# A change to a kernel

A Trainium2 kernel in raw Bass. Each change is traced through the code before it is run; then its result is given, and at the end why.

## The inputs

From the reference program:

~~~python
D_MODEL = 1024
BATCH = 1
SEQ = 1024
DEPTH = 1
DEC_BATCH = 8
DEC_SEQ = 1
PAST_LEN = 8192
PAGE_SIZE = 128
EPS = 1e-6
Q_BLOCK = 128
MLA_HEADS = 8
MLA_NOPE = 64
MLA_ROPE = 32
MLA_V = 64
Q_LORA = 256
KV_LORA = 128
ROPE_BASE = 10000.0
MLA_SCALE = (MLA_NOPE + MLA_ROPE) ** -0.5
DSA_HEADS = 8
DSA_HEAD_DIM = 64
DSA_SCALE = DSA_HEAD_DIM ** -0.5
IDX_HEADS = 8
IDX_DIM = 64
IDX_TOPK_MAX = 256
REL_BUCKETS = 32
REL_MAX_DIST = 128
N_EXPERTS = 64
TOP_K = 6
N_GROUPS = 8
TOPK_GROUPS = 4
D_EXPERT = 256
D_SHARED = 256
ROUTED_SCALE = 2.5
EXPERT_BLOCK = 128
MLA_OUT = MLA_HEADS * MLA_V
DSA_OUT = DSA_HEADS * DSA_HEAD_DIM
MIX_WIDTH = MLA_OUT + DSA_OUT
IN_SIZES = (Q_LORA, KV_LORA, MLA_ROPE, DSA_OUT, DSA_OUT, DSA_OUT, IDX_HEADS * IDX_DIM, IDX_DIM, IDX_HEADS)
D_IN = Q_LORA + KV_LORA + MLA_ROPE + 3 * DSA_OUT + IDX_HEADS * IDX_DIM + IDX_DIM + IDX_HEADS
kernel_name = 'hymba_mla_dsa_moe_adaln_step'
~~~

The reference program's inputs, by name, type and shape:

~~~text
x_prompt: float32 [1, 1024, 1024]
x_sample: float32 [8, 1, 1024]
cache_mla_latent: float32 [1, 640, 128, 128]
cache_mla_krope: float32 [1, 640, 128, 32]
cache_dsa_k: float32 [1, 640, 128, 8, 64]
cache_dsa_v: float32 [1, 640, 128, 8, 64]
cache_idx_k: float32 [1, 640, 128, 64]
page_table: int32 [8, 64]
c_prompt: float32 [1, 1024]
c_sample: float32 [8, 1024]
rel_bias: float32 [32, 8]
w_ada: float32 [1, 1024, 6144]
b_ada: float32 [1, 6144]
g_attn_norm: float32 [1, 1024]
w_in: float32 [1, 1024, 2536]
g_q_lora: float32 [1, 256]
w_q_up: float32 [1, 256, 768]
g_kv_lora: float32 [1, 128]
w_kv_up: float32 [1, 128, 1024]
g_mla_qn: float32 [1, 64]
g_mla_qr: float32 [1, 32]
g_mla_kn: float32 [1, 64]
g_mla_kr: float32 [1, 32]
g_dsa_q: float32 [1, 64]
g_dsa_k: float32 [1, 64]
w_out: float32 [1, 1024, 1024]
g_ffn_norm: float32 [1, 1024]
w_router: float32 [1, 1024, 64]
b_router: float32 [1, 64]
w_e_gu: float32 [1, 64, 1024, 512]
w_e_down: float32 [1, 64, 256, 1024]
w_s_gu: float32 [1, 1024, 512]
w_s_down: float32 [1, 256, 1024]
~~~

## The kernel

This version passes the check below. Parts that the changes do not touch are left out, as marked.

~~~python
import math
from contextlib import ExitStack
import numpy as np
import concourse.bass as bass
from concourse import mybir
F32 = mybir.dt.float32
I32 = mybir.dt.int32
U32 = mybir.dt.uint32
BF16 = mybir.dt.bfloat16
ALU = mybir.AluOpType
ACT = mybir.ActivationFunctionType
AX = mybir.AxisListType
RMAX = bass.bass_isa.ReduceOp.max
P = 128
D = 1024
KD = D // P
SEQ, NS, PAST, PAGE = 1024, 8, 8192, 128
NT = SEQ // P
NTOK = SEQ + NS
NPG = PAST // PAGE
EPS = 1e-6
H, NOPE, ROPE, VD = 8, 64, 32, 64
QK = NOPE + ROPE
QL, KVL, IDX = 256, 128, 64
MLA_SCALE = QK ** -0.5
DSA_SCALE = 64 ** -0.5
TOPK = 256
NB_REL = 32
NE, TK, NG, TKG, DE = 64, 6, 8, 4, 256
ROUTED_SCALE = 2.5
C_Q, C_KV, C_KR = 0, 256, 384
C_QD, C_KD, C_VD, C_QI, C_KI, C_WI = 416, 928, 1440, 1952, 2464, 2528
D_IN = 2536
NEG = -3.0e38
NC9 = NS + 1
GRP = 64
NQ = -(-(NE + (NTOK * TK - NE) // GRP) // 4)
# ... lines 38 to 46 left out
def shape_constants():
# ... lines 48 to 100 left out
    at, cols, n = {}, [], 0
    for k, v in c.items():
        at[k] = (n, v.shape[1])
# ... lines 104 to 115 left out
def build(nc, T):
    root = ExitStack()
    with root:
        sem_cache = {}
        def sem(name):
            if name not in sem_cache:
                sem_cache[name] = nc.alloc_semaphore(name)
            return sem_cache[name]
        stage_name = [""]
        def alloc(ctx):
            def sb(name, shape, dt=F32):
                return ctx.enter_context(nc.sbuf_tensor(stage_name[0] + name, shape, dt))
            def ps(name, dt=F32):
                return ctx.enter_context(nc.psum_tensor(stage_name[0] + name, [P, 512], dt))
            return sb, ps
        sb, _ = alloc(root)
        K = sb("K", [P, CONST.shape[1]])
        G = {"K": K, "c": lambda k: K[:, CONST_AT[k][0]:CONST_AT[k][0] + CONST_AT[k][1]]}
# ... lines 134 to 137 left out
        G["slot"] = sb("slot", [P, NT + 1, 8], I32)
        G["expert"] = sb("expert", [5, P], I32)
        G["loads"] = sb("loads", [1, 4 * NQ], I32)
        G["nblk"] = sb("nblk", [1, 2], I32)
        G["list"] = sb("list", [P, NBLK + 2], I32)
        G["pages"] = sb("pages", [P, NS // 2], I32)
        G["pagef"] = sb("pagef", [P, NS // 2])
# ... lines 145 to 151 stand in the diff
                weights_in = root.enter_context(ExitStack())
                G["Win"] = alloc(weights_in)[0]("Win", [P, KD, D_IN])
                G["x0"], G["s_x0"] = alloc(weights_in)[0]("x0", [P, D]), nc.alloc_semaphore("x_first")
                G["s_tail"] = nc.alloc_semaphore("in_last_stores")
                G["s_win"] = [nc.alloc_semaphore(f"win{g}") for g in range(len(in_cols()))]
            if st is stage_dispatch:
# ... lines 158 to 160 left out
            if st is stage_out:
                G["z"] = sb("z", [P, NT + 1, D])
            with ExitStack() as ctx:
                st(nc, T, G, sem, *alloc(ctx))
# ... lines 165 to 171 stand in the diff
                nc.clear_and_free_semaphores(G["s_wg"])
            nc.clear_and_free_semaphores(list(sem_cache.values()))
            nc.all_engine_barrier()
            sem_cache.clear()
def serial(eng, s):
    n = [0]
    def link(ins):
        n[0] += 1
        ins.then_inc(s, 1)
        eng.wait_ge(s, n[0])
    return link
def stage_ada(nc, T, G, sem, sb, ps):
# ... lines 184 to 187 left out
    W = [sb(f"Wada{i}", [P, 2048]) for i in range(KD)]
# ... lines 189 to 193 left out
    pt, pg, pm, pb = ps("pt"), ps("pg"), ps("pm"), ps("pb")
    s_k, s_c, s_w, s_b = sem("ada_const"), sem("ada_c"), [sem(f"ada_w{i}") for i in range(KD)], sem("ada_b")
    s_sc, s_cT, s_cTs, s_mm, s_mod, s_z = (sem("ada_" + n) for n in ("silu", "cT", "cTs", "mm", "mod", "z"))
    s_tr, s_gt, s_v = sem("ada_tr"), sem("ada_gt"), sem("ada_v")
    with nc.Block() as block:
        @block.sync
        def _(sp):
            sp.dma_start(K[:, :], T["const"]).then_inc(s_k, 16)
            sp.dma_start(cs[0:NS, :], T["c_sample"]).then_inc(s_c, 16)
            sp.dma_start(cs[NS:NC9, :], T["c_prompt"]).then_inc(s_c, 16)
            sp.dma_start(gr[:, :], T["g_attn_norm"][0].rearrange("(k p) -> k p", p=P)).then_inc(s_c, 16)
            for k in range(KD):
                sp.dma_start(W[k][:, :], T["w_ada"][0, k * P:(k + 1) * P, 0:2048]).then_inc(s_w[k], 16)
                if k == 0:
                    sp.wait_ge(s_z, 1)
                    for j in range(4):
                        sp.dma_start(badd[32 * j:32 * j + NC9, :], T["b_ada"][:, 512 * j:512 * j + 512].to_broadcast([NC9, 512])).then_inc(s_b, 16)
            sp.dma_start(G["x0"][:, :], T["x_prompt"][0, 0:P, :]).then_inc(G["s_x0"], 16)
        @block.scalar
        def _(act):
            act.wait_ge(s_c, 48)
            act.activation(sc[:, :], cs[:, :], ACT.Sigmoid).then_inc(s_sc, 1)
            act.wait_ge(s_w[KD - 2], 16)
            for (a, b), s in zip(in_cols(), G["s_win"]):
                act.dma_start(G["Win"][:, :, a:b], T["w_in"][0, :, a:b].rearrange("(k p) n -> p k n", p=P)).then_inc(s, 16)
        @block.tensor
        def _(pe):
            pe.wait_ge(s_k, 16)
# ... lines 222 to 225 left out
            pe.transpose(pg[:, 0:KD], gr[:, :], c("ident")[0:KD, 0:KD]).then_inc(s_gt, 1)
            pe.wait_ge(s_cTs, 1)
            pe.wait_ge(s_z, 1)
# ... lines 229 to 263 left out
def stage_in(nc, T, G, sem, sb, ps):
# ... lines 265 to 273 left out
    pr = [sb(f"pr{i}", [P, D_IN]) for i in range(3)]
    st, epst = sb("st", [P, 4, NTT]), sb("epst", [P, 1])
# ... lines 276 to 294 left out
    s_ss, s_rs, s_xn, s_t, s_h, s_p, s_e, s_eps, s_b, s_w2, s_v = (
        sem("in_" + n) for n in ("ss", "rstd", "xn", "t", "h", "p", "evac", "eps", "b", "weights", "v"))
    s_x, s_wc, s_cs = sem("in_x"), G["s_win"], [sem("in_cs0"), sem("in_cs1")]
    s_o, s_qT, s_ckT, s_q, s_root, s_rooted, s_rows, s_tT, s_te, s_rd, s_vc = (
        sem("mx_" + n) for n in ("o", "qT", "ckT", "q", "root", "rooted", "rows", "tT", "te", "stored", "vm"))
    s_lw, s_lm, s_lb, s_lmod = [sem(f"late_w{i}") for i in range(4)], sem("late_mm"), sem("late_bias"), sem("late_mod")
    late = lambda q: slice(512 * q, 512 * q + 512)
    NROOT = 7
    xp, xs = T["x_prompt"][0], T["x_sample"].rearrange("b s d -> (b s) d")
    with nc.Block() as block:
# ... lines 305 to 565 left out
        def _(dve):
# ... lines 567 to 570 left out
            def link(ins):
                go(ins)
                dve.wait_ge(s_v, done[0])
# ... lines 574 to 616 left out
            def mix(t):
# ... lines 618 to 642 left out
                dve.wait_ge(s_q, t + 1)
# ... lines 644 to 649 left out
                norm([(km[k][0:R, :, 0:NOPE], slice(0, 8), "g_mla_kn")], km[k][0:R, :, 0:NOPE], 8, 64, R)
# ... lines 651 to 663 left out
            for b in range(2):
                kept = pr[(NTT - 3) % 3]
                dve.tensor_tensor(kept[:, late(2 + b)], pp[b][:, :], kept[:, late(b)], ALU.add).then_inc(s_lmod, 1)
def stage_prompt(nc, T, G, sem, sb, ps):
    FIRST = TOPK // P
    widths = [(i + 1) * P for i in range(NT)]
    at = [sum(widths[FIRST:i]) for i in range(NT)]
    U = sb("U", [P, sum(widths[FIRST:])])
    thr = sb("thrU", [P, NT - FIRST], I32)
    ctxw, sbw, _ = scoped(nc)
    with ctxw:
# ... lines 675 to 681 stand in the diff
    ctx, sb1, ps1 = scoped(nc)
    with ctx:
# ... lines 684 to 781 stand in the diff
    kmT = sb("kmTs", [P, H, SEQ])
    kdT = sb("kdTs", [P, 4, SEQ])
    V = [sb("vmS", [P, NT, 512]), sb("vdS", [P, NT, 512])]
    qm = [sb(f"qmt{i}", [P, H, P]) for i in range(2)]
    qd = [sb(f"qdt{i}", [P, 4, P]) for i in range(2)]
    open_row = sb("open_row", [P, SEQ])
    mb = sb("mb", [P, H, 2 * P])
    S = [[sb(f"S{i}{a}", [P, SEQ]) for a in range(2)] for i in range(2)]
# ... lines 790 to 794 left out
    eq, rank, ones = sb("eq", [P, SEQ]), sb("rank", [P, SEQ]), sb("onecol", [P, 1])
    more = sb("more", [P, NT - FIRST])
    NP2, NSL, CH = NS // 2, PAGE + 1, 16
    SD, sthr, gpos, grow = G["SD"], G["thr"], G["gpos"], G["grow"]
# ... lines 799 to 802 left out
    zri = zA[:, :, :].rearrange("p a b -> p (a b)").bitcast(I32)[:, 0:NP2 * NSL].rearrange("p (n s) -> p n s", n=NP2)
    zrj = zB[:, :, :, :].rearrange("p a b c -> p (a b c)").bitcast(I32)[:, 0:NP2 * NSL].rearrange("p (n s) -> p n s", n=NP2)
# ... lines 805 to 811 left out
    pS = [[ps(f"aS{a}{b}") for b in range(2)] for a in range(2)]
    pT = [ps("aT0"), ps("aT1")]
    pO = [ps("aO0"), ps("aO1")]
    names = ("S", "nm", "P", "T", "evd", "eva", "O", "on", "row", "mb", "rs", "mx", "v", "fin", "bi", "inv", "inve")
    s_S, s_nm, s_P, s_T, s_evd, s_eva, s_O, s_on, s_row, s_mb, s_rs, s_mx, s_v, s_fin, s_bi, s_inv, s_inve = (sem("at_" + n) for n in names)
    s_q, s_out = [sem("at_q0"), sem("at_q1")], [sem("at_o0"), sem("at_o1")]
# ... lines 818 to 830 left out
    def evacuated(eng, upto):
        if dve_upto[upto]:
            eng.wait_ge(s_evd, dve_upto[upto])
        if upto - dve_upto[upto]:
            eng.wait_ge(s_eva, upto - dve_upto[upto])
    with nc.Block() as block:
        @block.sync
        def _(sp):
# ... lines 839 to 841 left out
            def queries(i):
                sl = slice(i * P, (i + 1) * P)
                sp.dma_start(qm[i % 2][0:QK, :, :], T["qmT"][:, :, sl].rearrange("h d s -> d h s")).then_inc(s_q[i % 2], 16)
                sp.dma_start(qd[i % 2][:, :, :], T["tdT"][0:4, :, sl].rearrange("h d s -> d h s")).then_inc(s_q[i % 2], 16)
            def keys(x):
# ... lines 847 to 849 left out
                sp.dma_start(kdT[:, :, sl], T["tdT"][4:8, :, sl].rearrange("h d s -> d h s")).then_inc(s_kv[x], 16)
# ... lines 851 to 880 left out
            pool.tensor_copy(open_row[:, SEQ - P:SEQ], c("causal")).then_inc(s_row, 1)
# ... lines 882 to 979 left out
        def evac(eng, n, dve):
            for x in range(gfirst[n], gfirst[n + 1]):
                if on_dve[x] == dve:
                    a, b0, cnt, _ = groups[x]
                    eng.wait_ge(s_T, x + 1)
                    if n >= 2:
                        eng.wait_ge(s_O, n - 1)
                    dst = PT[n % 2][a][:, b0:b0 + cnt, :].rearrange("p a q -> p (a q)")
                    if dve:
                        eng.tensor_copy(dst, pT[x % 2][:, 0:cnt * P]).then_inc(s_evd, 1)
                    else:
                        eng.activation(dst, pT[x % 2][:, 0:cnt * P], ACT.Copy).then_inc(s_eva, 1)
# ... lines 992 to 1021 left out
        def _(dve):
# ... lines 1023 to 1041 left out
            def scale_and_max(n):
# ... lines 1043 to 1049 left out
                for a in range(2):
                    dve.wait_ge(s_S, 2 * n + a + 1)
                    for x, (z, e) in enumerate(parts):
# ... lines 1053 to 1060 left out
                        dve.tensor_tensor_reduce(out=S[k][a][:, z:e], in0=pS[a][zb][:, z - 512 * zb:e - 512 * zb], in1=m,
                                                 scale=MLA_SCALE if g == 0 else DSA_SCALE, scalar=NEG, op0=ALU.add, op1=ALU.max,
# ... lines 1063 to 1073 left out
                link(dve.tensor_copy(zkey[:, 0:PAGE], c("iota")))
                link(dve.tensor_scalar(zpg[:, :], G["pagef"][:, :], float(PAGE), None, ALU.mult))
# ... lines 1076 to 1124 left out
                    link(dve.tensor_scalar(zgr[:, :], pO[0][:, 400:416], float(T["cache_idx_k"].shape[1] * PAGE - 1), None, ALU.min))
# ... lines 1126 to 1147 left out
            for n in range(NI + 1):
# ... lines 1149 to 1155 left out
                if n < NI:
                    i, g, p = items[n]
                    if g == 1 and FIRST <= i + 1 < NT:
                        select(i + 1 - FIRST, p)
# ... lines 1160 to 1171 left out
def scoped(nc):
    ctx = ExitStack()
    def sb(name, shape, dt=F32):
        return ctx.enter_context(nc.sbuf_tensor(name, shape, dt))
# ... lines 1176 to 1339 stand in the diff
    Wkv = sb("dWkv", [P, H, NOPE + VD])
    NR = 11
    LC = [sb(f"LC{i}", [P, 16, KVL]) for i in range(NR)]
    LF = [sb(f"LF{i}", [P, KVL]) for i in range(2)]
    NKR = 4
# ... lines 1345 to 1347 left out
    SQ_ = sb("SQ", [P, 4, 512])
# ... lines 1349 to 1353 left out
    qs = SQ_[0:NS, :, :].rearrange("p a n -> p (a n)")[:, 0:H * QK].rearrange("p (h d) -> p h d", h=H)
# ... lines 1355 to 1360 left out
    idx = sb("latidx", [P, NP2, 8], I32)
    idxf = sb("latidxf", [P, NP2, 8])
    CUT, EARLY = 64, 112
# ... lines 1364 to 1373 left out
    pT, pN = ps("eT0"), ps("eN")
# ... lines 1375 to 1378 left out
    (s_in, s_idx, s_v, s_pp, s_qt, s_T, s_ev, s_KN, s_sq, s_red, s_add, s_z, s_zi,
     s_S, s_fin, s_mx, s_am, s_M, s_ex, s_pv, s_on, s_o2, s_tm, s_g, s_rr, s_ot, s_nc, s_or, s_sb) = (sem("dm_" + n) for n in names)
    s_l = [sem(f"dm_l{j}") for j in range(8)]
    s_kr, s_f = [sem(f"dm_kr{j}") for j in range(NKR)], [sem("dm_f0"), sem("dm_f1")]
    NSEL = NT - FIRST
    SD = G["SD"]
# ... lines 1385 to 1403 left out
    for pr in range(NP2):
# ... lines 1405 to 1433 left out
        pr, r = divmod(u, per)
# ... lines 1435 to 1615 left out
            def evac(u):
                if u >= len(uses):
                    return
                pr, ch, k, cnt = uses[u]
                act.wait_ge(s_T, u + 1)
                if u >= 3:
                    v = u - 3
                    if uses[v][2] < 0:
                        act.wait_ge(s_rr, uses[v][0] * 9 + uses[v][1] + 1)
                    else:
                        act.wait_ge(s_KN, kn0[v] + uses[v][3])
                r = ROPE if (k < 0 and ch == 8) else P
                act.activation(LT[u % 3][0:r, 0:cnt * P], pT[0:r, 0:cnt * P], ACT.Copy).then_inc(s_ev, 1)
# ... lines 1629 to 1670 left out
            link(dve.tensor_tensor(idx[:, :, :], idxf[:, :, :], c("iota")[:, 0:8].unsqueeze(1).to_broadcast([P, NP2, 8]), ALU.add))
# ... lines 1672 to 1783 left out
                    link(dve.tensor_scalar(num[:, PAGE, :], num[:, PAGE, :], c("fresh_neg"), None, ALU.add))
# ... lines 1785 to 1866 left out
    junk, st, epst = sb("ojunk", [P, D]), sb("ost", [P, 3, NT + 1]), sb("oeps", [P, 1])
# ... lines 1868 to 1871 left out
    qb = [sb(f"yq{i}", [P, 512]) for i in range(4)]
    q8, k8, v8 = (sb(n, [NS, 512]) for n in ("yq8", "yk8", "yv8"))
    rel, rd = sb("yrel", [P, NB_REL, H]), sb("yrd", [P, NB_REL - 1, H])
    M, M2 = (sb(n, [P, 16, NB_REL - 1]) for n in ("yM", "yM2"))
    isf, notf, dist = (sb("y" + n, [P, 16]) for n in ("isf", "notf", "dist"))
    S, bias, top, X = sb("yS", [P, 16, H]), sb("ybias", [P, 16, H]), sb("ytop", [P, NS, H]), sb("yX", [P, 16, 2 * H])
# ... lines 1878 to 1882 left out
    s_y8, s_rel, s_q, s_k, s_vg = sem("dy_rows"), sem("dy_rel"), [sem(f"dy_q{i}") for i in range(4)], [sem(f"dy_k{j}") for j in range(16)], [sem("dy_v0"), sem("dy_v1")]
# ... lines 1884 to 1887 left out
    pT, pM, pY, pR = [ps(f"oT{i}") for i in range(2)], ps("oM"), [ps("oY0"), ps("oY1")], ps("oR")
    names = ("m", "mt", "mte", "y", "x1", "ss", "rt", "h", "ht", "hte", "r", "lg", "v", "z", "mi")
    s_m, s_mt, s_mte, s_y, s_x1, s_ss, s_rt, s_h, s_ht, s_hte, s_r, s_lg, s_v, s_z, s_mi = (sem("ou_" + n) for n in names)
# ... lines 1891 to 2115 left out
            def scores(a, b):
                for j in range(a, b):
                    dve.wait_ge(s_k[j], 16)
                    dve.wait_ge(s_q[j // 2 % 4], 16 * (j // 8 + 1))
                    link(dve.tensor_tensor(KS[j % 4][:, :], KS[j % 4][:, :], qb[j // 2 % 4][:, :], ALU.mult))
                    dve.tensor_reduce(S[:, j, :], KS[j % 4][:, :].rearrange("p (h d) -> p h d", h=H), AX.X, ALU.add).then_inc(s_sj, 1)
# ... lines 2122 to 2232 left out
    pA, pC, pZ = (ps(f"g{n}") for n in "ACZ")
    pB, pD, pE, pL = pZ[:, 0:64], pZ[:, 64:128], pA[:, 0:P], pZ[:, 256:256 + NBLK]
    WG, WD = sb("hWG", [P, KD, 2 * DE]), sb("hWD", [P, 2, D])
    X, Y = [sb(f"hX{i}", [P, D]) for i in range(2)], [sb(f"hY{i}", [P, D]) for i in range(2)]
# ... lines 2237 to 2244 left out
    s_in, s_v, s_sg, s_sel, s_cnt, s_eb, s_AB, s_lt, s_m, s_et, s_ex = (sem("gd_" + n) for n in names)
    W = NTT * NE
# ... lines 2247 to 2401 left out
            link(dve.tensor_scalar(tokf[:, :], c("iota")[:, 0:NTT], float(P), c("part"), ALU.mult, ALU.add))
# ... lines 2403 to 2497 left out
                dve.tensor_tensor(A[t][:, :, :], c("iota").unsqueeze(1).to_broadcast([P, TK, P]),
                                  posf[:, t, 0:TK].unsqueeze(2).to_broadcast([P, TK, P]), ALU.is_equal)
                for k in range(TK):
                    m = dve.tensor_scalar(B[t][:, k, :], c("iota")[:, 0:NBLK], blkf[:, t, k:k + 1], tokf[:, t:t + 1], ALU.is_equal, ALU.mult)
# ... lines 2502 to 2523 left out
    X = [sb(f"{pre}X{i}", [P, D]) for i in range(4)]
# ... lines 2525 to 2532 left out
    s_ix, s_xt, s_xe, s_gu, s_sg, s_a1, s_a, s_at, s_ate, s_y, s_ye, s_k = (sem(pre + n) for n in names)
    s_w, s_wd, s_x = ([sem(f"{pre}{n}{i}") for i in range(4)] for n in ("w", "wd", "x"))
    s_st = [sem(f"{pre}st{i}") for i in range(2)]
    s_z, s_wd0 = sem(pre + "z"), [sem(f"{pre}wd_first{i}") for i in range(4)]
# ... lines 2537 to 2707 left out
        def _(sp):
            pairs = sp.value_load(G["nblk"][0:1, 0:1], min_val=1, max_val=NQ)
            for u in range(2):
                sp.wait_ge(s_st[u], pairs * 16 + 16)
            sp.sem_inc(s_z, 1)
# ... lines 2713 to 2717 left out
    acc = [sb(f"cacc{i}", [P, D]) for i in range(2)]
    E = [sb(f"cE{i}", [P, TK, D]) for i in range(NE_)]
    W = [sb(f"cW{i}", [P, TK - NV, P]) for i in range(2)]
    gf, gfs = sb("cgf", [P, D]), sb("cgfs", [NS, D])
    pS = [[ps(f"cS{i}{n}") for n in range(2)] for i in range(2)]
    s_m, s_v, s_w, s_p, s_t, s_a, s_z, s_o = (sem("cb_" + n) for n in ("m", "v", "w", "p", "t", "a", "z", "o"))
# ... lines 2724 to 2727 left out
        def _(sp):
            sp.dma_start(gf[:, :], T["mod"][NS:NC9, 5 * D:6 * D].to_broadcast([P, D])).then_inc(s_m, 16)
            sp.dma_start(gfs[:, :], T["mod"][0:NS, 5 * D:6 * D]).then_inc(s_m, 16)
            for t, R in tiles():
                sp.wait_ge(s_z, t + 1)
                sp.dma_start(token_rows(y_p, y_s, t), z[0:R, t, :]).then_inc(s_o, 16)
            sp.wait_ge(s_o, 16 * (NT + 1))
        @block.gpsimd
        def _(pool):
            for t, R in tiles():
                if t >= NE_:
                    pool.wait_ge(s_p, t - NE_ + 1)
                    pool.wait_ge(s_a, t - NE_ + 1)
                for k in list(range(NV, TK)) + list(range(NV)):
                    pool.indirect_dma_start(out=E[t % NE_][0:R, k, :], out_offset=None, in_=T["yblk"],
                                            in_offset=bass.IndirectOffsetOnAxis(ap=G["slot"][0:R, t, k:k + 1], axis=0)
                                            ).then_inc((s_ev if k < NV else s_ep)[t % NE_], 16)
        @block.scalar
        def _(act):
            for t, R in tiles():
                if t >= 2:
                    act.wait_ge(s_p, t - 1)
                for k in range(NV, TK):
                    a = act.activation(W[t % 2][0:R, k - NV, 0:R], c("ident")[0:R, 0:R], ACT.Copy, scale=G["gate"][0:R, t, k:k + 1])
                a.then_inc(s_w, 1)
        @block.tensor
        def _(pe):
            for t, R in tiles():
                pe.wait_ge(s_w, t + 1)
                pe.wait_ge(s_ep[t % NE_], 16 * (TK - NV) * (t // NE_ + 1))
                if t >= 2:
                    pe.wait_ge(s_t, t - 1)
                for n in range(2):
                    for k in range(NV, TK):
                        m = pe.matmul(pS[t % 2][n][0:R, :], W[t % 2][0:R, k - NV, 0:R], E[t % NE_][0:R, k, n * 512:(n + 1) * 512],
                                      start=(k == NV), stop=(k == TK - 1))
                m.then_inc(s_p, 1)
# ... lines 2765 to 2798 left out
    arrays, T = {}, {}
# ... lines 2800 to 2802 left out
        T[name] = nc.dram_tensor(f"in_{name}", a.shape, mybir.dt.from_np(a.dtype), kind="ExternalInput").ap()
# ... lines 2804 to 2808 left out
        T[name] = nc.dram_tensor(f"s_{name}", shape, F32).ap()
# ... lines 2810 to 2814 left out
~~~

## The check

Each version is built for the chip and then run in the instruction-level simulator with its race detector on. The run must end, and the outputs must be finite and agree with the reference within bounds. A version can fail by a data race, a semaphore race, a deadlock, NaN or inf, wrong values, a read of memory that it has not written, or a refusal by the build. The simulator fills memory that was never written with NaN and refuses most reads of bytes that still belong to an earlier tile.

## Change 1, to the kernel above

~~~diff
--- before.py
+++ after.py
@@ -145,7 +145,7 @@
         G["SD"] = sb("SD", [P, NS // 2, PAGE + 1])
         G["thr"] = sb("sthr", [P, NS // 2])
         G["gpos"], G["grow"] = sb("gpos", [P, 16]), sb("grow", [P, 16], I32)
-        for st in (stage_ada, stage_in, stage_index, stage_prompt, stage_out, stage_dispatch, stage_routed,
+        for st in (stage_ada, stage_in, stage_prompt, stage_out, stage_dispatch, stage_routed,
                    stage_combine):
             stage_name[0] = st.__name__[6:] + "_"
             if st is stage_ada:
@@ -165,7 +165,7 @@
             if st is stage_in:
                 weights_in.close()
                 nc.clear_and_free_semaphores(G["s_win"] + [G["s_x0"]])
-            if st is stage_index:
+            if st is stage_prompt:
                 nc.clear_and_free_semaphores([G["s_tail"]])
             if st is stage_routed:
                 weights_ex.close()
@@ -675,7 +675,7 @@
         W = sbw("W", [P, U.shape[1]], I32)
         ctx, sb1, ps1 = scoped(nc)
         with ctx:
-            prompt_scores(nc, T, G, sem, sb1, ps1, U, W, FIRST, widths, at)
+            all_scores(nc, T, G, sem, sb1, ps1, U, W, FIRST, widths, at)
         ctx, sb1, ps1 = scoped(nc)
         with ctx:
             sample_mla(nc, T, G, sem, sb1, ps1, G["pagef"], W, thr, FIRST, widths, at)
@@ -684,98 +684,314 @@
         attend(nc, T, G, sem, sb1, ps1, U, thr, FIRST, widths, at)
 def bias_rows(T):
     return T["ysh"].rearrange("a b -> (a b)")[0:P * H * 384]
-def prompt_scores(nc, T, G, sem, sb, ps, U, W, FIRST, widths, at):
-    c = G["c"]
+def all_scores(nc, T, G, sem, sb, ps, U, W, FIRST, widths, at):
+    c, pages, pagef, SD = G["c"], G["pages"], G["pagef"], G["SD"]
     NSEL = NT - FIRST
     NPAIR = NSEL * H // 2
+    NP2, NQ, NKI = NS // 2, 4, 8
+    NG = NP2 * NQ
+    EARLY = SEQ - P
+    NFREE = 2
     kiT = sb("kiT", [P, SEQ])
     qi = [sb(f"qi{i}", [P, 4, P]) for i in range(2)]
     wi = sb("wiall", [P, NSEL, H])
     rl = [sb(f"rl{i}", [P, SEQ]) for i in range(4)]
+    rb, rb31, vb = sb("rb", [NB_REL, H]), sb("rb31", [NB_REL, H]), sb("vrel", [H, 384])
+    qr = sb("dqr", [NS, H, 2, IDX])
+    fk, fp = sb("dfk", [NS, IDX]), sb("dfp", [NS, H, IDX])
+    fs, fw, fpr = sb("dfs", [NS, H]), sb("dfw", [NS, 1]), sb("dfpr", [NS, NP2])
+    wf = sb("dwf", [NS, H])
+    WX = sb("dWX", [NS, 16, H])
+    wcol = sb("dwcol", [P, NP2])
+    WS = sb("dWS", [P, NP2, 16])
+    QB = sb("QB", [P, NS, 2, H])
+    idx, idxf = sb("didx", [P, NP2, NQ], I32), sb("didxf", [P, NP2, NQ])
+    KI = [sb(f"KI{i}", [P, 32, IDX]) for i in range(NKI)]
+    KT = [sb(f"KT{i}", [P, 512]) for i in range(8)]
+    RL = [sb(f"RL{i}", [P, 512]) for i in range(2)]
     neg = sb("negm", [P, SEQ], I32)
-    rb, rb31, vb = sb("rb", [NB_REL, H]), sb("rb31", [NB_REL, H]), sb("vrel", [H, 384])
-    pS = [[[ps(f"iS{i}{a}{b}") for b in range(2)] for a in range(2)] for i in range(2)]
-    s_k, s_wi, s_q, s_s, s_r, s_a, s_v, s_rel, s_bd, s_bv, s_bo, s_bt = (
-        sem("ix_" + n) for n in ("k", "wi", "q", "s", "relu", "acc", "v", "rel", "biasd", "biasv", "biaso", "biast"))
+    pT, pS, pZ = [ps("dT0"), ps("dT1")], ps("dS"), ps("dZ")
+    pU = [[ps(f"iS{i}{a}") for a in range(2)] for i in range(2)]
+    s_k, s_k7, s_wi, s_q, s_s, s_r, s_a, s_v, s_rel, s_bd, s_bv, s_bo, s_bt = (
+        sem("ix_" + n) for n in ("k", "k7", "wi", "q", "s", "relu", "acc", "v", "rel", "biasd", "biasv", "biaso", "biast"))
+    s_pg, s_dq, s_idx, s_qt, s_qb, s_T, s_evd, s_eva, s_S, s_R, s_z, s_wx, s_wc, s_ws, s_sd = (
+        sem("di_" + n) for n in ("pg", "q", "idx", "qt", "qb", "T", "evd", "eva", "S", "R", "z", "wx", "wc", "ws", "sd"))
+    s_kg = [sem(f"di_k{i}") for i in range(NKI)]
+    idx_rows = T["cache_idx_k"][0].rearrange("n (j s) d -> (n j) (s d)", j=NQ)
+    fresh = T["o11"].rearrange("l b s d -> (l b s) d")
+    units, at_unit = [], []
+    for n in range(NPAIR):
+        at_unit.append(len(units))
+        units += [(n, z) for z in range(0, widths[FIRST + n // 4], 512)]
+    at_unit.append(len(units))
+    LEAD = 4
+    pairs = [[LEAD + 2 * g, LEAD + 2 * g + 1] if g < 4 else [LEAD + 4 + g] for g in range(NG)]
+    def halves(g):
+        us = [i for n in pairs[g] for i in range(at_unit[n], at_unit[n + 1])]
+        return us[:len(us) // 2], us[len(us) // 2:]
+    def by_act(u):
+        g, j = divmod(u, 4)
+        return j % 2 == 1 or (j == 2 and g % 2 == 1)
+    n_act = [sum(by_act(v) for v in range(u + 1)) for u in range(4 * NG)]
+    n_dve = [u + 1 - n_act[u] for u in range(4 * NG)]
     with nc.Block() as block:
         @block.sync
         def _(sp):
-            sp.dma_start(kiT[:, :], T["tdT"][12, :, 0:SEQ]).then_inc(s_k, 16)
-            for j in range(NSEL):
+            def queries(j):
                 i = FIRST + j
                 if j >= 2:
-                    sp.wait_ge(s_s, 4 * (j - 1))
+                    sp.wait_ge(s_s, at_unit[4 * (j - 1)])
                 sp.wait_ge(s_q, 16 * j)
                 sp.dma_start(qi[j % 2][:, :, :], T["tdT"][8:12, :, i * P:(i + 1) * P].rearrange("h d s -> d h s")).then_inc(s_q, 16)
-                if j == 0:
-                    sp.dma_start(wi[:, :, :], T["wi"][FIRST * P:SEQ, :].rearrange("(t p) h -> p t h", p=P)).then_inc(s_wi, 16)
-                    sp.dma_start(rb[:, :], T["rel_bias"]).then_inc(s_rel, 16)
-                    sp.dma_start(rb31[:, :], T["rel_bias"][NB_REL - 1:NB_REL, :].to_broadcast([NB_REL, H])).then_inc(s_rel, 16)
+            sp.dma_start(pages[:, :], T["page_table"].rearrange("(a b) p -> (b p) a", b=2), allow_slow_non_contiguous=True).then_inc(s_pg, 16)
+            queries(0)
+            sp.dma_start(kiT[:, 0:EARLY], T["tdT"][12, :, 0:EARLY]).then_inc(s_k, 16)
+            qs = T["p"][SEQ:NTOK, C_QI:C_QI + 512].rearrange("b (h d) -> b h d", h=H)
+            for a in range(2):
+                sp.dma_start(qr[:, :, a, :], qs).then_inc(s_dq, 16)
+            sp.dma_start(wf[:, :], T["wi"][SEQ:NTOK, :]).then_inc(s_dq, 16)
+            sp.dma_start(fk[:, :], fresh).then_inc(s_dq, 16)
+            sp.dma_start(wi[:, 0:NSEL - 1, :], T["wi"][FIRST * P:EARLY, :].rearrange("(t p) h -> p t h", p=P)).then_inc(s_wi, 16)
+            sp.dma_start(rb[:, :], T["rel_bias"]).then_inc(s_rel, 16)
+            sp.dma_start(rb31[:, :], T["rel_bias"][NB_REL - 1:NB_REL, :].to_broadcast([NB_REL, H])).then_inc(s_rel, 16)
+            sp.wait_ge(G["s_tail"], 16 * 19)
+            sp.dma_start(kiT[:, EARLY:SEQ], T["tdT"][12, :, EARLY:SEQ]).then_inc(s_k7, 16)
+            sp.dma_start(wi[:, NSEL - 1, :], T["wi"][EARLY:SEQ, :]).then_inc(s_k7, 16)
+            for j in range(1, NSEL):
+                queries(j)
             sp.wait_ge(s_bv, 2)
             flat = T["score"].rearrange("a b -> (a b)")[0:H * 384]
             sp.dma_start(flat.rearrange("(h y) -> h y", h=H), vb[:, :]).then_inc(s_bo, 16)
             sp.wait_ge(s_bo, 16)
             sp.dma_start(bias_rows(T).rearrange("(p x) -> p x", p=P), flat.rearrange("(o x) -> o x", o=1).to_broadcast([P, H * 384])).then_inc(s_bt, 16)
+        @block.gpsimd
+        def _(pool):
+            pool.wait_ge(s_idx, 1)
+            for g in range(NG):
+                if g == NFREE:
+                    pool.wait_ge(G["s_tail"], 16 * 19)
+                if g >= NKI:
+                    pool.wait_ge(s_T, 4 * (g - NKI + 1))
+                if g >= 4:
+                    pool.wait_ge(s_kg[(g - 4) % NKI], 16 * ((g - 4) // NKI + 1))
+                pool.indirect_dma_start(out=KI[g % NKI][:, :, :].rearrange("p s d -> p (s d)"), out_offset=None, in_=idx_rows,
+                                        in_offset=bass.IndirectOffsetOnAxis(ap=idx[:, g // NQ, g % NQ:g % NQ + 1], axis=0)).then_inc(s_kg[g % NKI], 16)
         @block.tensor
         def _(pe):
+            def scores(i):
+                n, z = units[i]
+                j, p = divmod(n, H // 2)
+                w = min(512, widths[FIRST + j] - z)
+                if p == 0 and z == 0:
+                    pe.wait_ge(s_q, 16 * (j + 1))
+                    if j == NSEL - 1:
+                        pe.wait_ge(s_k7, 32)
+                if i >= 2:
+                    pe.wait_ge(s_r, 2 * (i - 1))
+                for a in range(2):
+                    r = slice(64 * a, 64 * a + 64)
+                    m = pe.matmul(pU[i % 2][a][:, 0:w], qi[j % 2][r, p, :], kiT[r, z:z + w], start=True, stop=True)
+                m.then_inc(s_s, 1)
+            def turns(g, js):
+                if g >= NG:
+                    return
+                if js[0] == 0:
+                    pe.wait_ge(s_kg[g % NKI], 16 * (g // NKI + 1))
+                for j in js:
+                    u = 4 * g + j
+                    if u >= 2:
+                        if by_act(u - 2):
+                            pe.wait_ge(s_eva, n_act[u - 2])
+                        else:
+                            pe.wait_ge(s_evd, n_dve[u - 2])
+                    for a in range(4):
+                        s = 8 * j + 2 * a
+                        m = pe.transpose(pT[u % 2][:, a * P:(a + 1) * P], KI[g % NKI][:, s:s + 2, :].rearrange("p s d -> p (s d)"), c("ident"))
+                    m.then_inc(s_T, 1)
+            def products(g):
+                if g == 0:
+                    pe.wait_ge(s_bv, 2)
+                    pe.wait_ge(s_qb, 1)
+                    pe.wait_ge(s_ws, 1)
+                else:
+                    pe.wait_ge(s_R, g)
+                pe.wait_ge(s_evd, n_dve[4 * g + 3])
+                pe.wait_ge(s_eva, n_act[4 * g + 3])
+                pr = g // NQ
+                for j in range(4):
+                    m = pe.matmul(pS[32 * j:32 * j + 32, :], QB[:, 2 * pr:2 * pr + 2, :, :].rearrange("p q s h -> p (q s h)"),
+                                  KT[(4 * g + j) % 8][:, :], start=True, stop=True)
+                m.then_inc(s_S, 1)
+            def weigh(g):
+                pr, q = divmod(g, NQ)
+                pe.wait_ge(s_R, g + 1)
+                if q == 0 and pr >= 2:
+                    pe.wait_ge(s_sd, pr - 1)
+                h0 = 256 * (pr % 2)
+                z = pZ[:, h0:h0 + 256].rearrange("p (q g u w) -> p q g u w", q=2, g=NQ, u=4)
+                for a in range(4):
+                    m = pe.matmul(z[:, :, q, :, 2 * a:2 * a + 2], RL[g % 2][:, a * P:(a + 1) * P], WS[:, pr, :], start=True, stop=True)
+                m.then_inc(s_z, 1)
             pe.wait_ge(s_k, 16)
-            for n in range(NPAIR):
-                j, p = divmod(n, H // 2)
-                if p == 0:
-                    pe.wait_ge(s_q, 16 * (j + 1))
-                if n >= 2:
-                    pe.wait_ge(s_r, 2 * n - 2)
-                w = widths[FIRST + j]
-                for z in range(0, w, 512):
-                    for a in range(2):
-                        r = slice(64 * a, 64 * a + 64)
-                        m = pe.matmul(pS[n % 2][a][z // 512][:, 0:min(512, w - z)], qi[j % 2][r, p, :], kiT[r, z:min(z + 512, w)],
-                                      start=True, stop=True)
-                m.then_inc(s_s, 1)
+            for i in (0, 1):
+                scores(i)
+            pe.wait_ge(s_dq, 64)
+            for h in range(H):
+                m = pe.transpose(pZ[:, h * NS:(h + 1) * NS], qr[:, h, :, :].rearrange("b a d -> b (a d)"), c("ident")[0:NS, 0:NS])
+            m.then_inc(s_qt, 1)
+            for i in (2, 3):
+                scores(i)
+            pe.wait_ge(s_wx, 1)
+            pe.matmul(pZ[:, 256:256 + NP2], WX[:, :, :].rearrange("b r h -> b (r h)"), c("pair_of")[0:NS, :], start=True, stop=True)
+            pe.matmul(pZ[:, 256 + NP2:256 + 2 * NP2], c("last_of")[0:NS, :], fpr[:, :], start=True, stop=True).then_inc(s_wc, 1)
             pe.wait_ge(s_bd, 1)
-            pe.wait_ge(s_r, 2 * NPAIR)
-            pe.matmul(pS[0][0][0][0:H, 0:384], rb[:, :], c("rel_onehot")[0:NB_REL, :], start=True, stop=True).then_inc(s_bv, 1)
+            pe.matmul(pS[0:H, 0:384], rb[:, :], c("rel_onehot")[0:NB_REL, :], start=True, stop=True).then_inc(s_bv, 1)
+            pe.wait_ge(G["s_tail"], 16 * 19)
+            turns(0, range(4))
+            for g in range(NG):
+                early, late = halves(g)
+                turns(g + 1, (0, 1))
+                for i in early:
+                    scores(i)
+                turns(g + 1, (2, 3))
+                products(g)
+                for i in late:
+                    scores(i)
+                if g:
+                    weigh(g - 1)
+            weigh(NG - 1)
         @block.scalar
         def _(act):
-            for n in range(NPAIR):
-                w = widths[FIRST + n // 4]
-                act.wait_ge(s_s, n + 1)
+            def relu(i):
+                n, z = units[i]
+                w = min(512, widths[FIRST + n // 4] - z)
+                act.wait_ge(s_s, i + 1)
                 for a in range(2):
                     h = 2 * n + a
-                    if h >= 4:
+                    if z == 0 and h >= 4:
                         act.wait_ge(s_a, h - 3)
-                    for z in range(0, w, 512):
-                        m = act.activation(rl[h % 4][:, z:min(z + 512, w)], pS[n % 2][a][z // 512][:, 0:min(512, w - z)],
-                                           ACT.Relu, scale=IDX ** -0.5)
-                    m.then_inc(s_r, 1)
+                    act.activation(rl[h % 4][:, z:z + w], pU[i % 2][a][:, 0:w], ACT.Relu, scale=IDX ** -0.5).then_inc(s_r, 1)
+            def evac(g, j):
+                u = 4 * g + j
+                if g >= NG or not by_act(u):
+                    return
+                act.wait_ge(s_T, u + 1)
+                if u >= 8:
+                    act.wait_ge(s_S, (u - 8) // 4 + 1)
+                act.activation(KT[u % 8][:, :], pT[u % 2][:, :], ACT.Copy).then_inc(s_eva, 1)
+            for i in range(LEAD):
+                relu(i)
             act.wait_ge(s_bv, 1)
-            act.activation(vb[:, :], pS[0][0][0][0:H, 0:384], ACT.Copy).then_inc(s_bv, 1)
+            act.activation(vb[:, :], pS[0:H, 0:384], ACT.Copy).then_inc(s_bv, 1)
+            for j in range(4):
+                evac(0, j)
+            for g in range(NG):
+                early, late = halves(g)
+                for j in (0, 1):
+                    evac(g + 1, j)
+                for i in early:
+                    relu(i)
+                for j in (2, 3):
+                    evac(g + 1, j)
+                act.wait_ge(s_S, g + 1)
+                if g >= 2:
+                    act.wait_ge(s_z, g - 1)
+                act.activation(RL[g % 2][:, :], pS[:, :], ACT.Relu, scale=IDX ** -0.5).then_inc(s_R, 1)
+                for i in late:
+                    relu(i)
         @block.vector
         def _(dve):
             link = serial(dve, s_v)
-            dve.wait_ge(s_wi, 16)
-            link(dve.tensor_scalar(wi[:, :, :], wi[:, :, :], H ** -0.5, None, ALU.mult))
+            dve.wait_ge(s_pg, 16)
+            link(dve.tensor_copy(pagef[:, :], pages[:, :]))
+            link(dve.tensor_scalar(idxf[:, :, :], pagef[:, :].unsqueeze(2).to_broadcast([P, NP2, NQ]), float(NQ), None, ALU.mult))
+            link(dve.tensor_tensor(idx[:, :, :], idxf[:, :, :], c("iota")[:, 0:NQ].unsqueeze(1).to_broadcast([P, NP2, NQ]), ALU.add))
+            dve.sem_inc(s_idx, 1)
+            link(dve.memset(QB[:, :, :, :], 0.0))
+            dve.wait_ge(s_dq, 64)
+            link(dve.tensor_scalar(wf[:, :], wf[:, :], H ** -0.5, None, ALU.mult))
+            link(dve.tensor_tensor(WX[:, :, :], c("row_half")[0:NS, :].rearrange("b (r h) -> b r h", h=H),
+                                   wf[:, :].unsqueeze(1).to_broadcast([NS, 16, H]), ALU.mult))
+            link(dve.tensor_tensor(fp[:, :, :], qr[:, :, 0, :], fk[:, :].unsqueeze(1).to_broadcast([NS, H, IDX]), ALU.mult))
+            link(dve.tensor_reduce(fs[:, :], fp[:, :, :], AX.X, ALU.add))
+            link(dve.tensor_scalar(fs[:, :], fs[:, :], IDX ** -0.5, 0.0, ALU.mult, ALU.max))
+            link(dve.tensor_tensor(fs[:, :], fs[:, :], wf[:, :], ALU.mult))
+            link(dve.tensor_reduce(fw[:, :], fs[:, :], AX.X, ALU.add))
+            link(dve.tensor_scalar(fpr[:, :], c("pair_of")[0:NS, :], fw[:, 0:1], None, ALU.mult))
+            dve.sem_inc(s_wx, 1)
             dve.wait_ge(s_rel, 32)
             link(dve.tensor_tensor(rb[:, :], rb[:, :], rb31[:, :], ALU.subtract))
             dve.tensor_scalar(rb[:, :], rb[:, :], 1.0 / DSA_SCALE, None, ALU.mult).then_inc(s_bd, 1)
-            n = 0
-            for j in range(NSEL):
-                w, a = widths[FIRST + j], at[FIRST + j]
-                u = U[:, a:a + w]
-                for h in range(H):
-                    dve.wait_ge(s_r, n + 1)
-                    if n:
-                        dve.wait_ge(s_a, n)
-                    if h == 0:
-                        dve.tensor_scalar(u, rl[n % 4][:, 0:w], wi[:, j, h:h + 1], 0.0, ALU.mult, ALU.add).then_inc(s_a, 1)
-                    else:
-                        dve.scalar_tensor_tensor(out=u, in0=rl[n % 4][:, 0:w], scalar=wi[:, j, h:h + 1], in1=u,
-                                                 op0=ALU.mult, op1=ALU.add).then_inc(s_a, 1)
-                    n += 1
-                dve.wait_ge(s_a, n)
-                link(dve.tensor_tensor(U[:, a + w - P:a + w], U[:, a + w - P:a + w], c("causal"), ALU.add))
-                link(dve.tensor_scalar(neg[:, 0:w], u.bitcast(I32), 31, 1, ALU.arith_shift_right, ALU.logical_shift_right))
-                link(dve.tensor_tensor(W[:, a:a + w], u.bitcast(I32), neg[:, 0:w], ALU.bitwise_xor))
+            dve.wait_ge(s_qt, 1)
+            for a in range(2):
+                link(dve.tensor_copy(QB[64 * a:64 * a + 64, :, a, :], pZ[64 * a:64 * a + 64, 0:64].rearrange("p (h b) -> p b h", h=H)))
+            dve.sem_inc(s_qb, 1)
+            dve.wait_ge(s_wi, 16)
+            link(dve.tensor_scalar(wi[:, 0:NSEL - 1, :], wi[:, 0:NSEL - 1, :], H ** -0.5, None, ALU.mult))
+            def head(h):
+                n, a = divmod(h, 2)
+                j = n // 4
+                w, z = widths[FIRST + j], at[FIRST + j]
+                u = U[:, z:z + w]
+                if h == 8 * (NSEL - 1):
+                    dve.wait_ge(s_k7, 32)
+                    link(dve.tensor_scalar(wi[:, j, :], wi[:, j, :], H ** -0.5, None, ALU.mult))
+                dve.wait_ge(s_r, 2 * at_unit[n + 1] - 1 + a)
+                if h:
+                    dve.wait_ge(s_a, h)
+                if h % 8 == 0:
+                    dve.tensor_scalar(u, rl[h % 4][:, 0:w], wi[:, j, 0:1], 0.0, ALU.mult, ALU.add).then_inc(s_a, 1)
+                else:
+                    dve.scalar_tensor_tensor(out=u, in0=rl[h % 4][:, 0:w], scalar=wi[:, j, h % 8:h % 8 + 1], in1=u,
+                                             op0=ALU.mult, op1=ALU.add).then_inc(s_a, 1)
+                if h % 8 == 7:
+                    if h == 7:
+                        dve.wait_ge(G["s_tail"], 16 * 19)
+                    dve.wait_ge(s_a, h + 1)
+                    link(dve.tensor_tensor(U[:, z + w - P:z + w], U[:, z + w - P:z + w], c("causal"), ALU.add))
+                    link(dve.tensor_scalar(neg[:, 0:w], u.bitcast(I32), 31, 1, ALU.arith_shift_right, ALU.logical_shift_right))
+                    link(dve.tensor_tensor(W[:, z:z + w], u.bitcast(I32), neg[:, 0:w], ALU.bitwise_xor))
+            def evac(g, j):
+                u = 4 * g + j
+                if g >= NG or by_act(u):
+                    return
+                dve.wait_ge(s_T, u + 1)
+                if u >= 8:
+                    dve.wait_ge(s_S, (u - 8) // 4 + 1)
+                dve.tensor_copy(KT[u % 8][:, :], pT[u % 2][:, :]).then_inc(s_evd, 1)
+            def take(pr):
+                dve.wait_ge(s_z, NQ * (pr + 1))
+                for a in range(2):
+                    r = slice(64 * a, 64 * a + 64)
+                    h0 = 256 * (pr % 2) + a * P
+                    link(dve.tensor_copy(SD[r, pr, 0:PAGE], pZ[r, h0:h0 + P]))
+                dve.sem_inc(s_sd, 1)
+            for h in range(4):
+                head(h)
+            dve.wait_ge(s_wc, 1)
+            link(dve.tensor_copy(wcol[:, :], pZ[:, 256:256 + NP2]))
+            link(dve.tensor_tensor(SD[:, :, PAGE], pZ[:, 256 + NP2:256 + 2 * NP2], c("fresh_neg").to_broadcast([P, NP2]), ALU.add))
+            for pr in range(NP2):
+                link(dve.tensor_scalar(WS[:, pr, :], c("own_slot"), wcol[:, pr:pr + 1], None, ALU.mult))
+            dve.sem_inc(s_ws, 1)
+            for h in range(4, 2 * LEAD):
+                head(h)
+            evac(0, 0)
+            evac(0, 2)
+            for g in range(NG):
+                hs = [2 * n + a for n in pairs[g - 1] for a in range(2)] if g else []
+                evac(g + 1, 0)
+                for h in hs[:len(hs) // 2]:
+                    head(h)
+                evac(g + 1, 2)
+                for h in hs[len(hs) // 2:]:
+                    head(h)
+                if g % NQ == 2 and g > NQ:
+                    take(g // NQ - 1)
+            for n in pairs[NG - 1]:
+                for a in range(2):
+                    head(2 * n + a)
+            take(NP2 - 1)
 def attend(nc, T, G, sem, sb, ps, U, thr, FIRST, widths, at):
     c = G["c"]
     bias = sb("bias", [P, H, 2 * P])
@@ -1176,164 +1392,6 @@
     def ps(name, w=512):
         return ctx.enter_context(nc.psum_tensor(name, [P, w], F32))
     return ctx, sb, ps
-def stage_index(nc, T, G, sem, sb, ps):
-    c, pages, pagef, SD = G["c"], G["pages"], G["pagef"], G["SD"]
-    NP2, NQ, NKI = NS // 2, 4, 8
-    NG = NP2 * NQ
-    KI = [sb(f"KI{i}", [P, 32, IDX]) for i in range(NKI)]
-    qr = sb("dqr", [NS, H, 2, IDX])
-    fk, fp = sb("dfk", [NS, IDX]), sb("dfp", [NS, H, IDX])
-    fs, fw, fpr = sb("dfs", [NS, H]), sb("dfw", [NS, 1]), sb("dfpr", [NS, NP2])
-    wf = sb("dwf", [NS, H])
-    WX = sb("dWX", [NS, 16, H])
-    wcol = sb("dwcol", [P, NP2])
-    WS = sb("dWS", [P, NP2, 16])
-    QB = sb("QB", [P, NS, 2, H])
-    KT = [sb(f"KT{i}", [P, 512]) for i in range(8)]
-    RL = [sb(f"RL{i}", [P, 512]) for i in range(2)]
-    idx, idxf = sb("didx", [P, NP2, NQ], I32), sb("didxf", [P, NP2, NQ])
-    pT, pS, pZ = [ps(f"dT{i}") for i in range(4)], [ps("dS0"), ps("dS1")], [ps("dZ0"), ps("dZ1")]
-    s_pg, s_q, s_idx, s_qt, s_qb, s_T, s_evd, s_eva, s_S, s_R, s_v, s_z, s_wx, s_wc, s_ws, s_sd = (
-        sem("di_" + n) for n in ("pg", "q", "idx", "qt", "qb", "T", "evd", "eva", "S", "R", "v", "z", "wx", "wc", "ws", "sd"))
-    s_k = [sem(f"di_k{i}") for i in range(NKI)]
-    idx_rows = T["cache_idx_k"][0].rearrange("n (j s) d -> (n j) (s d)", j=NQ)
-    fresh = T["o11"].rearrange("l b s d -> (l b s) d")
-    with nc.Block() as block:
-        @block.sync
-        def _(sp):
-            sp.dma_start(pages[:, :], T["page_table"].rearrange("(a b) p -> (b p) a", b=2), allow_slow_non_contiguous=True).then_inc(s_pg, 16)
-            qi = T["p"][SEQ:NTOK, C_QI:C_QI + 512].rearrange("b (h d) -> b h d", h=H)
-            for a in range(2):
-                sp.dma_start(qr[:, :, a, :], qi).then_inc(s_q, 16)
-            sp.dma_start(wf[:, :], T["wi"][SEQ:NTOK, :]).then_inc(s_q, 16)
-            sp.dma_start(fk[:, :], fresh).then_inc(s_q, 16)
-            sp.wait_ge(G["s_tail"], 16 * 19)
-        @block.gpsimd
-        def _(pool):
-            pool.wait_ge(s_idx, 1)
-            for g in range(NG):
-                if g >= NKI:
-                    pool.wait_ge(s_T, 4 * (g - NKI + 1))
-                if g >= 4:
-                    pool.wait_ge(s_k[(g - 4) % NKI], 16 * ((g - 4) // NKI + 1))
-                pool.indirect_dma_start(out=KI[g % NKI][:, :, :].rearrange("p s d -> p (s d)"), out_offset=None, in_=idx_rows,
-                                        in_offset=bass.IndirectOffsetOnAxis(ap=idx[:, g // NQ, g % NQ:g % NQ + 1], axis=0)).then_inc(s_k[g % NKI], 16)
-        @block.tensor
-        def _(pe):
-            pe.wait_ge(s_q, 64)
-            for h in range(H):
-                m = pe.transpose(pZ[0][:, h * NS:(h + 1) * NS], qr[:, h, :, :].rearrange("b a d -> b (a d)"), c("ident")[0:NS, 0:NS])
-            m.then_inc(s_qt, 1)
-            pe.wait_ge(s_wx, 1)
-            pe.matmul(pZ[1][:, 0:NP2], WX[:, :, :].rearrange("b r h -> b (r h)"), c("pair_of")[0:NS, :], start=True, stop=True)
-            pe.matmul(pZ[1][:, NP2:2 * NP2], c("last_of")[0:NS, :], fpr[:, :], start=True, stop=True).then_inc(s_wc, 1)
-            def turns(g):
-                if g >= NG:
-                    return
-                pe.wait_ge(s_k[g % NKI], 16 * (g // NKI + 1))
-                for j in range(4):
-                    u = 4 * g + j
-                    if u >= 4:
-                        pe.wait_ge(s_eva if u % 2 else s_evd, (u - 4) // 2 + 1)
-                    for a in range(4):
-                        s = 8 * j + 2 * a
-                        m = pe.transpose(pT[j][:, a * P:(a + 1) * P], KI[g % NKI][:, s:s + 2, :].rearrange("p s d -> p (s d)"), c("ident"))
-                    m.then_inc(s_T, 1)
-            def products(g):
-                if g >= 2:
-                    pe.wait_ge(s_R, g - 1)
-                pe.wait_ge(s_evd, 2 * g + 2)
-                pe.wait_ge(s_eva, 2 * g + 2)
-                pr = g // NQ
-                for j in range(4):
-                    m = pe.matmul(pS[g % 2][32 * j:32 * j + 32, :], QB[:, 2 * pr:2 * pr + 2, :, :].rearrange("p q s h -> p (q s h)"),
-                                  KT[(4 * g + j) % 8][:, :], start=True, stop=True)
-                m.then_inc(s_S, 1)
-            def weigh(g):
-                pr, q = divmod(g, NQ)
-                pe.wait_ge(s_R, g + 1)
-                if q == 0 and pr >= 2:
-                    pe.wait_ge(s_sd, pr - 1)
-                z = pZ[pr % 2][:, 0:2 * P].rearrange("p (q g u w) -> p q g u w", q=2, g=NQ, u=4)
-                for a in range(4):
-                    m = pe.matmul(z[:, :, q, :, 2 * a:2 * a + 2], RL[g % 2][:, a * P:(a + 1) * P], WS[:, pr, :], start=True, stop=True)
-                m.then_inc(s_z, 1)
-            turns(0)
-            pe.wait_ge(s_qb, 1)
-            pe.wait_ge(s_ws, 1)
-            for g in range(NG):
-                turns(g + 1)
-                products(g)
-                if g:
-                    weigh(g - 1)
-            weigh(NG - 1)
-        @block.scalar
-        def _(act):
-            def evac(u):
-                act.wait_ge(s_T, u + 1)
-                if u >= 8:
-                    act.wait_ge(s_S, (u - 8) // 4 + 1)
-                act.activation(KT[u % 8][:, :], pT[u % 4][:, :], ACT.Copy).then_inc(s_eva, 1)
-            evac(1)
-            evac(3)
-            for g in range(NG):
-                if g + 1 < NG:
-                    evac(4 * g + 5)
-                    evac(4 * g + 7)
-                act.wait_ge(s_S, g + 1)
-                if g >= 2:
-                    act.wait_ge(s_z, g - 1)
-                act.activation(RL[g % 2][:, :], pS[g % 2][:, :], ACT.Relu, scale=IDX ** -0.5).then_inc(s_R, 1)
-        @block.vector
-        def _(dve):
-            link = serial(dve, s_v)
-            dve.wait_ge(s_pg, 16)
-            link(dve.tensor_copy(pagef[:, :], pages[:, :]))
-            link(dve.tensor_scalar(idxf[:, :, :], pagef[:, :].unsqueeze(2).to_broadcast([P, NP2, NQ]), float(NQ), None, ALU.mult))
-            link(dve.tensor_tensor(idx[:, :, :], idxf[:, :, :], c("iota")[:, 0:NQ].unsqueeze(1).to_broadcast([P, NP2, NQ]), ALU.add))
-            dve.sem_inc(s_idx, 1)
-            link(dve.memset(QB[:, :, :, :], 0.0))
-            dve.wait_ge(s_q, 64)
-            link(dve.tensor_scalar(wf[:, :], wf[:, :], H ** -0.5, None, ALU.mult))
-            link(dve.tensor_tensor(WX[:, :, :], c("row_half")[0:NS, :].rearrange("b (r h) -> b r h", h=H),
-                                   wf[:, :].unsqueeze(1).to_broadcast([NS, 16, H]), ALU.mult))
-            link(dve.tensor_tensor(fp[:, :, :], qr[:, :, 0, :], fk[:, :].unsqueeze(1).to_broadcast([NS, H, IDX]), ALU.mult))
-            link(dve.tensor_reduce(fs[:, :], fp[:, :, :], AX.X, ALU.add))
-            link(dve.tensor_scalar(fs[:, :], fs[:, :], IDX ** -0.5, 0.0, ALU.mult, ALU.max))
-            link(dve.tensor_tensor(fs[:, :], fs[:, :], wf[:, :], ALU.mult))
-            link(dve.tensor_reduce(fw[:, :], fs[:, :], AX.X, ALU.add))
-            link(dve.tensor_scalar(fpr[:, :], c("pair_of")[0:NS, :], fw[:, 0:1], None, ALU.mult))
-            dve.sem_inc(s_wx, 1)
-            dve.wait_ge(s_qt, 1)
-            for a in range(2):
-                link(dve.tensor_copy(QB[64 * a:64 * a + 64, :, a, :], pZ[0][64 * a:64 * a + 64, 0:64].rearrange("p (h b) -> p b h", h=H)))
-            dve.sem_inc(s_qb, 1)
-            dve.wait_ge(s_wc, 1)
-            link(dve.tensor_copy(wcol[:, :], pZ[1][:, 0:NP2]))
-            link(dve.tensor_tensor(SD[:, :, PAGE], pZ[1][:, NP2:2 * NP2], c("fresh_neg").to_broadcast([P, NP2]), ALU.add))
-            for pr in range(NP2):
-                link(dve.tensor_scalar(WS[:, pr, :], c("own_slot"), wcol[:, pr:pr + 1], None, ALU.mult))
-            dve.sem_inc(s_ws, 1)
-            def evac(u):
-                dve.wait_ge(s_T, u + 1)
-                if u >= 8:
-                    dve.wait_ge(s_S, (u - 8) // 4 + 1)
-                dve.tensor_copy(KT[u % 8][:, :], pT[u % 4][:, :]).then_inc(s_evd, 1)
-            def take(pr):
-                dve.wait_ge(s_z, NQ * (pr + 1))
-                for a in range(2):
-                    r = slice(64 * a, 64 * a + 64)
-                    link(dve.tensor_copy(SD[r, pr, 0:PAGE], pZ[pr % 2][r, a * P:a * P + P]))
-                dve.sem_inc(s_sd, 1)
-            evac(0)
-            evac(2)
-            for g in range(NG):
-                if g + 1 < NG:
-                    evac(4 * g + 4)
-                    evac(4 * g + 6)
-                if g % NQ == 2 and g > NQ:
-                    take(g // NQ - 1)
-            take(NP2 - 1)
 def sample_mla(nc, T, G, sem, sb, ps, pagef, W, thr, FIRST, widths, at):
     c = G["c"]
     NP2, NSL = NS // 2, PAGE + 1
~~~

### Trace

Step 1, hunks in order.
- Stage list: `stage_index` is dropped.
- The `s_tail` clear moves to the end of `stage_prompt`.
- `prompt_scores` becomes `all_scores`, called with U and W already allocated.
- `all_scores` merges both bodies. PSUM is `pT` (2 banks), `pS` (1), `pZ` (1) and `pU` (4). It has new sems `ix_k7` and `di_*`, a unit list, and interleaved loops on PE, ACT and DVE.
- `stage_index` is removed; it had four `pT`, two `pS` and two `pZ`.

Step 2, space and early writes. Do tiles land on bytes that stage_in's last stores still read? Win is 8*2536*4 = 81152 B and x0 is 4096 B, so 85248 B above G held loads that are already consumed. The new tiles stack as follows: U 16896, thr 24, W 16896, kiT 4096, qi 4096, wi 192, rl 16384, rb/rb31/vb 1600, giving 60184. qr through idxf add about 7900, giving about 68.1 KB. KI0 ends near 76.3 KB, KI1 near 84.5 KB, and KI2 passes 85248. `if g == NFREE: pool.wait_ge(G["s_tail"], 16 * 19)` guards KI2 onward. KT and RL are written only after `turns(0, ...)`, which follows PE's s_tail wait. `neg` is first written at h = 7, after DVE's s_tail wait. The placement is consistent. The total reaches about 158 KB plus G, whose full size is left out.

Step 3, DRAM reads. kiT[0:896] and wi rows 256..895 are read at once. The last 128 columns and rows, and `queries(1..5)`, come after sp's s_tail wait. Which 19 stores feed s_tail is in left-out lines. The removed stage read p, the sample wi and o11 before that wait too, so only tile 7's rows are newly sensitive, and those are behind the wait. s_k7 takes two DMAs and is waited at 32 by PE (j = 5) and by DVE (h = 40).

Step 4, units. The widths are 384, 512, 640, 768, 896, 1024. Pairs 0..7 have one unit each and 8..23 have two, 40 in all. `pairs` gives g=0 [4,5], g=3 [10,11], g=4 [12], g=15 [23], so every pair after LEAD appears once. `scores(i)` waits s_r 2(i-1): i=2 waits 2 and i=39 waits 76, which is both halves of unit i-2. `queries(2)` waits s_s 4 and `queries(3)` waits 8, matching the last reader of each qi slot.

Step 5, could the interleaving deadlock? In g=0, early is unit 4 and late is unit 5. relu(4) needs s_a >= 5 for h=8, from heads 4..7 issued before the loop. In g=2, early is pair 8, which needs heads 12..15 of pair 6; DVE runs them between `evac(3, 0)` and `evac(3, 2)`, and PE issues turns 2,3 only after the early scores. No cycle arises, since evac(3,0) needs only turns 0,1. In g=4, pair 12 needs pair 10, the first half of that trip. At g=15, `evac(16, ...)` returns and turns returns. Pool g=8 waits s_T 4, and g=15 waits 32. There is no cycle.

Step 6, evacuation counts. Act takes j=1, j=3, and j=2 in odd g. n_act[3]=2, n_act[7]=5, n_dve[7]=3. Both engines increment in rising u. PE at u waits for u-2, so each pT bank is free. KT slot u-8 is held until s_S (u-8)//4+1. RL[g%2] waits s_z g-1, which is weigh(g-2). The single pS waits s_R g before products(g), and its early use by the bias matmul ends at s_bv 2. These close.

Step 7, operands. Scalar and vector reads of PSUM, transposes into fp32 banks, and WS/RL shapes keep their earlier forms. The new broadcasts are copied from the removed stage. `z[:, :, q, :, 2a:2a+2]` takes 16 of the 2*4*4*8 = 256 columns of a half of pZ, in bounds.

Step 8, pZ, now one bank instead of two. The first use is PE transposing queries to `pZ[:, h * NS:(h + 1) * NS]`, which raises s_qt. DVE performs `dve.sem_inc(s_wx, 1)` and only afterwards handles rb, waits s_qt, and copies `QB[...]` from `pZ[64 * a:64 * a + 64, 0:64]`. PE after scores(2), scores(3) executes `pe.wait_ge(s_wx, 1)` and writes `pZ[:, 256:256 + NP2]`. Does anything put the QB copy before that write? s_qb is waited only in products(0). s_wx is raised before the copy. So PE may write partitions 0..127 of the bank while DVE reads columns 0..63 of partitions 0..63, then of 64..127, in it. The bytes differ, but the bank and quadrants are the same. The Trainium skill's PSUM page says a TensorE write and a VectorE read on one bank and quadrant collide even at disjoint columns, and that guarding must be by bank and quadrant. This stays open.

Step 9, the same bank later. weigh(0..3) write half 0, and weigh(4..7) write half 256. At pr=1 `if q == 0 and pr >= 2` skips the s_sd wait. DVE calls `take(0)` at g=6 after s_z 4 and heads 26, 27, reading `pZ[r, h0:h0 + P]` from half 0. PE at g=5, 6, 7 runs weigh(4), weigh(5), weigh(6) into half 256, waiting only on s_R 5, 6, 7. Neither products(6) nor weigh(5) waits on take(0), and take(0) waits on nothing past weigh(3). take(1) at g=10 likewise meets weigh(9) on half 0. The byte waits are right (pr=2 waits s_sd 1), yet the bank accesses are unordered. In the old form `pZ[pr % 2]` put these in different banks.

Step 10, do the bits matter here? Each pZ matmul is a lone `start=True, stop=True`, so clearing the bank's has_written bits loses no sum. Values remain right unless the collision corrupts them.

Step 11, remaining places. Semaphore names within all_scores are distinct. s_q is chained by `sp.wait_ge(s_q, 16 * j)`, and s_dq is waited at its full 64. s_tail has increments only from stage_in and is cleared after the stage. `pages` is loaded before pagef is read. The last weigh(15) precedes take(3), whose s_z 16 covers it.

Step 12, weighing. Scheduling, counts and memory reuse all close on printed lines. What stays open is pZ: PE writes and DVE reads of one bank and the same quadrants, with no ordering, first at the QB copy against the WX matmul and again at take(0) against weigh(4..6). The lack of order is certain; the doubt is whether the checker treats disjoint columns of a bank as a conflict. The forecast is a PSUM bank conflict reported as a race.

Verdict before the run: it fails with a data race (chance of passing: 40 in 100).

### Result

The version failed with a data race.

~~~text
PsumBankConflict: PSUM bank conflict (core 0): PE WRITE(dZ) and the earlier DVE READ(dZ) both use PSUM bank 3, partitions 0-31, and nothing orders them: the earlier instruction is DVE instruction #621 and engine PE is only synchronized with DVE instructions through #618.
Prior Instruction I-4228 : DVE TensorCopy wait:S[di_qt]>=1 out=[dt.float32@QB_set:[[128, 64], [16, 8], [1, 8]]] in=[dt.float32@dZ_set:[[512, 64], [1, 8], [8, 8]]]  update:S[ix_v]++1
Current Instruction I-3215 :  PE Matmult wait:S[di_wx]>=1 out=[dt.float32@dZ_set+256:[[512, 128], [1, 4]]] in=[dt.float32@K_set+2159:[[2459, 8], [1, 4]], dt.float32@dWX_set:[[128, 8], [1, 128]]] start_tensor_calc=True stop_tensor_calc=True tile_size=(32, 128) tile_position=(0, 0) 
~~~

## Trying a fix

Steps 8 and 9 found this: `dZ` in bank 3 is `pZ`; DVE #621 is the `QB` copy, and PE's matmul at `dZ_set+256`, released by `di_wx`, is the `WX` product, synchronized only through #618. `take` against `weigh` lacks the same order.

~~~diff
--- before.py
+++ after.py
@@ -826,6 +826,6 @@
                 pr, q = divmod(g, NQ)
                 pe.wait_ge(s_R, g + 1)
-                if q == 0 and pr >= 2:
-                    pe.wait_ge(s_sd, pr - 1)
+                if q == 0 and pr >= 1:
+                    pe.wait_ge(s_sd, pr)
                 h0 = 256 * (pr % 2)
                 z = pZ[:, h0:h0 + 256].rearrange("p (q g u w) -> p q g u w", q=2, g=NQ, u=4)
@@ -843,4 +843,5 @@
                 scores(i)
             pe.wait_ge(s_wx, 1)
+            pe.wait_ge(s_qb, 1)
             pe.matmul(pZ[:, 256:256 + NP2], WX[:, :, :].rearrange("b r h -> b (r h)"), c("pair_of")[0:NS, :], start=True, stop=True)
             pe.matmul(pZ[:, 256 + NP2:256 + 2 * NP2], c("last_of")[0:NS, :], fpr[:, :], start=True, stop=True).then_inc(s_wc, 1)
@@ -987,5 +988,5 @@
                 for h in hs[len(hs) // 2:]:
                     head(h)
-                if g % NQ == 2 and g > NQ:
+                if g % NQ == 1 and g > NQ:
                     take(g // NQ - 1)
             for n in pairs[NG - 1]:
~~~

`s_qb` orders both `QB` copies before the `WX` product. `weigh(4)`, `weigh(8)` and `weigh(12)` now wait for the preceding `take`. Left at g = 6, `take(0)` would follow `evac(7, 0)`, whose turns follow `weigh(4)`, a deadlock; at g = 5 it needs only `weigh(3)` and turns already issued. The same holds at 9 and 13. The remaining risk is a fault hidden later, in early writes beside `stage_in`'s last stores or in left-out lines. Chance of passing: 86 in 100.

The patched version passed the check.

The run confirms the three hunks together; none was tested alone, and the patched version was not run on a chip. The patch cures the fault and gives up overlap of `take` with the next pair's `weigh`. "needs only `weigh(3)` and turns already issued" is false: before `take(0)`, heads 24 and 25 also await ACT's relus of pair 12, and `evac(6, 0)` awaits `s_S` 5. The wait for `s_qb` in `products(0)` is now redundant.

## Why change 1 failed

The rule is to order two engines by bank and quadrant, not by bytes. It comes from the Trainium skill's PSUM page, which measured matmul writes against VectorE reads at disjoint columns raising the error and spoiling reads, so a chip's results can be wrong when the accesses overlap in time. In the removed `stage_index`, `pZ[0]` and `pZ[1]` kept the `QB` copy and the `WX` product in two banks.

The trace in hindsight. The forecast before the first run was right, and step 8 decided it.

Step 5 is false in "heads 12..15 of pair 6": pair 6 holds heads 12 and 13. The relus of pair 8 wait for `s_a` 13 and 14, so those two suffice, and they alone stand between the two `evac` calls. "evac(3,0) needs only turns 0,1" is false too: it also waits for `s_S` 2, which `products(1)` has raised by then. The finding of no cycle stands.

Step 9 is false in "take(0) waits on nothing past weigh(3)": the earlier `evac(7, 0)` waits for `s_T` 29, issued after `weigh(4)`. `weigh(6)` follows the turn u=34, which waits for `evac(8, 0)`, issued after `take(0)`. Of the three, only `weigh(5)` was unordered, and no run showed that conflict. Step 12 repeats "weigh(4..6)". The patched version orders it.

The doubt over disjoint columns is settled: the checker treats them as a conflict. Step 2's placement and step 3's stores rest on left-out lines, so step 12's "all close on printed lines" is false.

To carry over. When a merge packs data from several PSUM tiles into one bank, list each engine's accesses to that bank and quadrant, even at disjoint columns, and find an order between every two of them that are on different engines. Here that is a semaphore raised after the read and awaited on PE before the next matmul write.
